# A change to a kernel

A Trainium2 kernel in raw Bass. Each change is traced through the code before it is run; then its result is given, and at the end why.

## The inputs

From the reference program:

~~~python
D_MODEL = 1024
BATCH = 1
SEQ = 1024
DEPTH = 1
CHUNK = 64
LEFT_CHUNKS = 8
BAND = LEFT_CHUNKS + 1
CONV_WIDTH = D_MODEL // 2
CONV_GROUP = 64
CONV_GROUPS = CONV_WIDTH // CONV_GROUP
CONV_K = 3
HEAD_DIM = 64
N_HEADS = (D_MODEL - CONV_WIDTH) // HEAD_DIM
ATTN_WIDTH = N_HEADS * HEAD_DIM
MIX_WIDTH = CONV_WIDTH + ATTN_WIDTH
IN_COLS = 3 * CONV_WIDTH + 3 * ATTN_WIDTH
REL_CLIP = 128
REL_TABLE = (CHUNK - 1) + REL_CLIP + 1
D_FF = 4 * D_MODEL
EPS = 1e-6
NEG_INF = -1e30
kernel_name = "hybrid_conv_chunkattn_block"
_drawn_inputs = setup_inputs
def setup_inputs(seed: int = 0) -> dict:
    key = jax.random.key(seed)
    ks = jax.random.split(key, 16)
    f32 = jnp.float32
    nrm = lambda k, shp, sc: jax.random.normal(k, shp, f32) * sc
    gain = lambda k, shp: 1.0 + 0.01 * jax.random.normal(k, shp, f32)
    return {
        "x": jax.random.normal(ks[0], (BATCH, SEQ, D_MODEL), f32),
        "norm_mix_g": gain(ks[1], (DEPTH, D_MODEL)),
        "w_in": nrm(ks[2], (DEPTH, D_MODEL, IN_COLS), D_MODEL ** -0.5),
        "conv_w": nrm(ks[3], (DEPTH, CONV_K, CONV_WIDTH), CONV_K ** -0.5),
        "conv_b": nrm(ks[4], (DEPTH, CONV_WIDTH), 0.01),
        "q_norm_g": gain(ks[5], (DEPTH, HEAD_DIM)),
        "k_norm_g": gain(ks[6], (DEPTH, HEAD_DIM)),
        "rel_bias": nrm(ks[7], (DEPTH, N_HEADS, REL_TABLE), 0.1),
        "conv_out_g": gain(ks[8], (DEPTH, CONV_WIDTH)),
        "attn_out_g": gain(ks[9], (DEPTH, ATTN_WIDTH)),
        "w_out": nrm(ks[10], (DEPTH, MIX_WIDTH, D_MODEL), MIX_WIDTH ** -0.5),
        "norm_mlp_g": gain(ks[11], (DEPTH, D_MODEL)),
        "w_mlp_in": nrm(ks[12], (DEPTH, D_MODEL, D_FF), D_MODEL ** -0.5),
        "w_mlp_out": nrm(ks[13], (DEPTH, D_FF, D_MODEL), D_FF ** -0.5),
    }
def setup_inputs(seed=0):
    import zlib
    import numpy as np
    out = dict(_drawn_inputs(seed))
    spreads = {}
    factors = {'norm_mix_g': 3.826,
     'conv_b': 64.0,
     'q_norm_g': 8.0,
     'k_norm_g': 8.0,
     'conv_out_g': 58.037,
     'attn_out_g': 56.689,
     'norm_mlp_g': 36.648,
     'rel_bias': 5.814}
    for name, (base, spread) in spreads.items():
        noise = np.random.default_rng([zlib.crc32(name.encode()), seed]).standard_normal(out[name].shape)
        drawn = base * np.exp(spread * noise) if base else spread * noise
        out[name] = __import__('jax').numpy.asarray(drawn.astype(out[name].dtype))
    for name, factor in factors.items():
        out[name] = (out[name] * factor).astype(out[name].dtype)
    return out
~~~

## The kernel

This version passes the check below. Parts that the changes do not touch are left out, as marked.

~~~python
import concourse.bass as bass
from concourse import mybir
from contextlib import ExitStack
F32 = mybir.dt.float32
F32R = mybir.dt.float32r
ALU = mybir.AluOpType
ACT = mybir.ActivationFunctionType
AX = mybir.AxisListType
P = 128
SEQ = 1024
DM = 1024
FF = 4 * DM
CHUNK = 64
LEFT = 8
CW = DM // 2
HD = 64
NHEAD = CW // HD
NTAB = 192
CLIP = 128
EPS = 1e-6
NEG = -1e30
NT = SEQ // P
KD = DM // P
HALF = 512
NH2 = SEQ // HALF
NPAIR = CW // P
PAIR = P // HD
MAXB = LEFT * CHUNK // P + 1
BANDW = MAXB * P
UNITS = NT * PAIR
FT = 4
NFB = FF // (FT * P)
REVW = BANDW + P - 1
VARY = BANDW - 2 * P
SKEW = REVW - VARY
PASSES = ((0, 0), (0, 1), (1, 0))
HI, LO = 0, 1
CBASE = {"q": 3 * CW, "k": 4 * CW, "v": 5 * CW, "C": CW, "H": 2 * CW, "B": 0}
ORDER = ("q", "k", "v", "C", "H", "B")
NW = len(ORDER)
NSLOT = 3
def build(nc, x, norm_mix_g, w_in, conv_w, conv_b, q_norm_g, k_norm_g, rel_bias,
          conv_out_g, attn_out_g, w_out, norm_mlp_g, w_mlp_in, w_mlp_out, out):
    ctx = ExitStack()
    with ctx:
        BASE = 16512
        KB = 1024
        RA, RB, RC, RD, RE = (BASE + KB * o for o in (0, 64, 96, 128, 192))
        def plan(at):
            cur = [at]
            def put(name, shape, dt):
                size = 4
                for n in shape[1:]:
                    size *= n
                t = nc.alloc_sbuf_tensor_at(name, list(shape), dt, offset=cur[0])
                cur[0] += (size + 31) // 32 * 32
                return t
            return put, cur
# ... lines 59 to 83 left out
        WO_EARLY = NSLOT
        kT = put("kT", [P, 2, SEQ], F32R)
        V = put("V", [P, NT, PAIR, 2, HD], F32R)
# ... lines 87 to 116 left out
        def col(t):
            c = (t + NT // 2) % NT * P
            return slice(c, c + P)
        W0, W1_, W2_, CB, CG, AG = range(6)
        PJ = ctx.enter_context(nc.psum_tensor("PJ", [P, 2, HALF], F32))
        SC = ctx.enter_context(nc.psum_tensor("SC", [P, 2 * HALF], F32))
        PT = ctx.enter_context(nc.psum_tensor("PT", [P, 2 * HALF], F32))
        OB = ctx.enter_context(nc.psum_tensor("OB", [P, HALF], F32))
        SS = ctx.enter_context(nc.psum_tensor("SS", [P, HALF], F32))
        UP, UQ = OB[:, 0:2 * P].rearrange("p (b c) -> p b c", b=2), OB[:, 2 * P:4 * P]
        MM2BANK = [SC[:, 0:HALF], SC[:, HALF:2 * HALF], PT[:, 0:HALF], PT[:, HALF:2 * HALF], OB[:, :], SS[:, :]]
        revd = nc.dram_tensor("revd", [NHEAD, REVW], F32, kind="Internal").ap()
        skewd = nc.dram_tensor("skewd", [NHEAD, P, SKEW], F32, kind="Internal").ap()
# ... lines 130 to 140 left out
        s = {n: ctx.enter_context(nc.semaphore(n)) for n in names}
        PRIMED = 3
        def wait_alone(eng, sem, value):
            eng.wait_ge(sem, value)
            eng.sem_inc(s["passed"], 1)
        x_in = [ctx.enter_context(nc.semaphore(f"x_in{i}")) for i in range(NT)]
        raw_in = [ctx.enter_context(nc.semaphore(f"raw_in{i}")) for i in range(2)]
        wor_in = [ctx.enter_context(nc.semaphore(f"wor_in{i}")) for i in range(KD)]
        xr_in = [ctx.enter_context(nc.semaphore(f"xr_in{i}")) for i in range(NT)]
# ... lines 150 to 154 left out
        N_B = NPAIR * NW
        RAW_B = N_B // 2
        G = 2 * NW
        D_ORDER = (("w1", 0), ("w1", 1), ("w2", 0), ("w2", 1), ("w1", 2), ("w2", 2), ("w1", 3), ("w2", 3))
        ND = len(D_ORDER)
        block = ctx.enter_context(nc.Block())
        @block.sync
        def _(sp):
            def load_in(it, w, more=0):
                cols = bass.ds(it * P + (CBASE[ORDER[w]] + more * P), P)
                sp.dma_start(raw_k[:, w % 2], w_in_t[:, :, cols]).then_inc(raw_in[w % 2], 16)
            for t in range(NT):
                sp.dma_start(xin[:, t, :], x_t[:, t, :]).then_inc(x_in[t], 16)
                if t == 0:
                    sp.dma_start(gB[:, :], bass.AP(norm_mix_g.tensor, 0, [[0, P], [1, DM]])).then_inc(s["g_in"], 16)
                if t in (1, 3):
                    load_in(0, t // 2)
            for i, g in enumerate((q_norm_g, k_norm_g)):
                for r in range(PAIR):
                    sp.dma_start(gqk[r * HD:(r + 1) * HD, i:i + 1], g.rearrange("o d -> d o"),
                                 allow_slow_non_contiguous=True).then_inc(s["prm_in"], 16)
            for j, g in ((W0, conv_w[0, 0]), (W1_, conv_w[0, 1]), (W2_, conv_w[0, 2]), (CB, conv_b[0]),
                         (CG, conv_out_g[0]), (AG, attn_out_g[0])):
                sp.dma_start(prm_all[:, j, :], g.rearrange("(i p) -> p i", p=P),
                             allow_slow_non_contiguous=True).then_inc(s["prm_in"], 16)
            sp.wait_ge(s["rev_built"], 3)
            sp.dma_start(revd, rev[:, :]).then_inc(s["rev_out"], 16)
            with sp.Fori(1, NPAIR) as nxt:
                for w in range(2, NW + 2):
                    sp.wait_ge(s["w_ready"], nxt * NW + (w - 1 - NW))
                    load_in(nxt, w % NW, -1 if w < NW else 0)
            for w in range(2, NW):
                sp.wait_ge(s["w_ready"], (NPAIR - 1) * NW + w - 1)
                load_in(NPAIR - 1, w)
            sp.wait_ge(s["proj_done"], PRIMED + (NPAIR - 1) * G + 9)
            for k in range(KD):
                sp.dma_start(woraw[:, 2 * k:2 * k + 2, 0:HALF],
                             w_out[0, k * P:(k + 1) * P, :].rearrange("p (a c) -> p a c", a=2)).then_inc(wor_in[k], 16)
            def load_mlp(b, j, more=0):
                kind, f = D_ORDER[j]
                f += more * FT
                if kind == "w1":
                    sp.dma_start(raw_k[:, j % 2], w1_t[:, :, bass.ds(b * (FT * P) + f * P, P)]).then_inc(raw_in[j % 2], 16)
                else:
                    sp.dma_start(raw[:, j % 2, :], w_mlp_out[0, bass.ds(b * (FT * P) + f * P, P), :]).then_inc(raw_in[j % 2], 16)
            for j in range(2):
                sp.wait_ge(s["w_ready"], N_B - 1 + j)
                load_mlp(0, j)
            sp.wait_ge(s["mix_done"], 1)
            for t in range(NT):
                sp.dma_start(h[:, t, :], x_t[:, t, :]).then_inc(xr_in[t], 16)
            sp.dma_start(gB[:, :], bass.AP(norm_mlp_g.tensor, 0, [[0, P], [1, DM]])).then_inc(s["g_again"], 16)
            with sp.Fori(2, NFB + 1) as nxt:
                for j in range(2, ND + 2):
                    sp.wait_ge(s["w_ready"], nxt * ND + (N_B + j - 1 - 2 * ND))
                    load_mlp(nxt, j % ND, -2 if j < ND else -1)
            for j in range(2, ND):
                sp.wait_ge(s["w_ready"], N_B + (NFB - 1) * ND + j - 1)
                load_mlp(NFB - 1, j)
            for t in range(NT):
                sp.wait_ge(s["acc_done"], (NFB - 1) * 2 * NT + 2 * (t + 1))
                sp.dma_start(out_t[:, t, :], h[:, t, :]).then_inc(s["out_written"], 16)
            sp.wait_ge(s["out_written"], 16 * NT)
        @block.gpsimd
        def _(pool):
            nc.gpsimd.memset(ident[:, :], 0.0).then_inc(s["consts"], 1)
            pool.wait_ge(s["consts"], 1)
            nc.gpsimd.affine_select(out=ident[:, :], in_=ident[:, :], compare_op=ALU.not_equal, fill=1.0, base=0,
                                    pattern=[[-1, P]], channel_multiplier=1).then_inc(s["consts"], 1)
            with pool.Fori(0, NPAIR) as it:
                for w in range(NW):
                    sl = w % NSLOT
# ... lines 227 to 242 left out
                    nc.gpsimd.tensor_copy(hi, src).then_inc(s["whi_done"], 1)
                    pool.wait_ge(s["whi_done"], b * ND + (N_B + j + 1))
                    nc.gpsimd.tensor_tensor(lo, src, hi.bitcast(F32), ALU.subtract).then_inc(s["w_ready"], 1)
        GROUPS = (("q", 0), ("k", 0), ("v", 0), ("q", 1), ("k", 1), ("v", 1),
                  ("C", 0), ("H", 0), ("B", 0), ("C", 1), ("H", 1), ("B", 1))
        QKGROUP = (0, 1, 3, 4)
        TURN = (-1, 0, 2, 3, 4, 6)
        OTURN = (5, 9)
        LAST_OTURN = 7
        NLEAD = 4
        REST = (G - NLEAD) * 3 * KD
        FILL = (15,) * 12 + (12,) * 4
        FILL_LAST = (14,) * 13 + (10, 0, 0)
        def half(n):
            return slice(n * HALF, (n + 1) * HALF)
        def zbuf(n):
            return n % 2 if n < 4 else 2
        def keys(u):
            return min(u // 2 + 1, MAXB)
        def score_at(u):
            return P if keys(u) == MAXB else 0
        @block.scalar
        def _(act):
            act.sem_inc(s["ss_read"], 2)
            act.dma_start(rb[:, :], rel_bias[0]).then_inc(s["rel_in"], 16)
            act.wait_ge(s["masks_ok"], 3)
            act.activation(osd[:, 0:1], eps[:, 0:1], ACT.Sqrt).then_inc(s["act_warm"], 1)
            def x_stats(t):
                act.wait_ge(x_in[t], 16)
                if t:
                    act.wait_ge(s["ssx_done"], t)
                act.activation(junk[:, :], xin[:, t, :], ACT.Square, accum_out=ssx[:, t:t + 1]).then_inc(s["ssx_done"], 1)
                act.wait_ge(s["ssx_done"], t + 1)
                act.activation(sdx[:, t:t + 1], ssx[:, t:t + 1], ACT.Sqrt, bias=eps[:, 0:1],
                               scale=1.0 / DM).then_inc(s["sdx_done"], 1)
            def x_hi(t):
                act.wait_ge(s["tr_done"], t + 1)
                act.activation(actT[:, HI, :, t * P:(t + 1) * P],
                               (SC, PT)[t % 2][:, :].rearrange("p (k c) -> p k c", c=P), ACT.Copy).then_inc(s["xhi_done"], 1)
# ... lines 282 to 285 left out
            def squares(it, n, src):
                act.activation(sq[:, zbuf(n)], src, ACT.Square).then_inc(s["sq_done"], 1)
                act.activation(sqh[:, n % 2], src, ACT.Square).then_inc(s["sqh_done"], 1)
            def take(it, n):
                if n >= 2:
                    act.wait_ge(s["qklo_done"], it * 4 + (n - 1))
                g = QKGROUP[n]
                act.wait_ge(s["proj_done"], it * G + (PRIMED + g + 1))
                act.activation(zs[:, n % 2], PJ[:, g % 2], ACT.Copy).then_inc(s["zs_done"], 1)
                squares(it, n, PJ[:, g % 2])
            def deviation(it, n):
                act.wait_ge(s["ones_done"], it * 6 + (n + 1))
                act.activation(sq[:, zbuf(n)], SS[:, :], ACT.Sqrt, bias=eps[:, 0:1], scale=1.0 / HD).then_inc(s["ss_read"], 1)
            def qk_hi(it, n):
                act.wait_ge(s["zn_done"], it * 4 + (n + 1))
                act.activation((qT, kT)[n % 2][:, HI, half(n // 2)], zs[:, n % 2], ACT.Copy).then_inc(s["hi_done"], 1)
            def v_copy(it, n):
                g = 2 + 3 * n
                act.wait_ge(s["proj_done"], it * G + (PRIMED + g + 1))
                act.activation(vT[:, :], PJ[:, g % 2], ACT.Copy).then_inc(s["vcopy_done"], 1)
            def v_hi(it, n):
                act.wait_ge(s["vt_done"], it * 2 + (n + 1))
                act.activation(V[:, 4 * n:4 * n + 4, :, HI],
                               PT[:, HALF:SEQ].rearrange("p (t a d) -> p t a d", t=4, a=PAIR), ACT.Copy
                               ).then_inc(s["vhi_done"], 1)
            def c_copy(it, n):
                g = 6 + 3 * n
                act.wait_ge(s["proj_done"], it * G + (PRIMED + g + 1))
                if n:
                    act.wait_ge(s["u_done"], it * 2 + 1)
                act.activation(cs[:, :], PJ[:, g % 2], ACT.Copy).then_inc(s["cs_done"], 1)
            def exps(it, u):
                L = P * keys(u)
                act.wait_ge(s["sm_done"], it * UNITS + (u + 1))
                act.activation(prob[:, u % 2, 0:L], prob[:, u % 2, 0:L], ACT.Exp, bias=negm[:, u:u + 1], scale=-1.0,
                               accum_out=esum[:, u:u + 1]).then_inc(s["exp_done"], 1)
            def pt_hi(it, u):
                L = P * keys(u)
                act.wait_ge(s["pt_done"], it * UNITS + (u + 1))
                act.activation(pT[:, HI, 0:L], PT[:, 0:L], ACT.Copy).then_inc(s["pthi_done"], 1)
            def o_dev(it, g):
                act.wait_ge(s["oss_done"], it * 2 + (g + 1))
                act.activation(osd[:, :], oss[:, :], ACT.Sqrt, bias=eps[:, 0:1], scale=1.0 / HD).then_inc(s["osd_done"], 1)
            def o_store(it, g):
                act.wait_ge(s["ot_done"], it * 2 + (g + 1))
                act.activation(ymix[:, 4 * g:4 * g + 4, bass.ds(it + NPAIR, 1), :].rearrange("p t o c -> p t (o c)"),
                               SS[:, :].rearrange("p (t c) -> p t c", c=P), ACT.Copy,
                               scale=prm[:, AG:AG + 1]).then_inc(s["ss_read"], 1)
            def bias_load(it):
                for lo, hi, c0 in ((0, HD, 0), (HD, P, CHUNK)):
                    c1 = BANDW - CHUNK if lo == 0 else BANDW
                    act.dma_start(bias[lo:hi, :, c0:VARY],
                                  bass.AP(revd.tensor, it * (PAIR * REVW), [[0, hi - lo], [REVW, PAIR], [1, VARY - c0]])
                                  ).then_inc(s["bias_in"], 16)
                    act.dma_start(bias[lo:hi, :, VARY:c1],
                                  bass.AP(skewd.tensor, it * (PAIR * P * SKEW) + (lo * (SKEW - 1) + P - 1),
                                          [[SKEW - 1, hi - lo], [P * SKEW, PAIR], [1, c1 - VARY]])
                                  ).then_inc(s["bias_in"], 16)
            def ym_hi(t):
                act.activation(actT[:, HI, :, col(t)], ymix[:, t], ACT.Copy).then_inc(s["ymhi_done"], 1)
            def wo_hi(k):
                act.wait_ge(wor_in[k], 16)
                act.activation(wo[:, k, HI, :].rearrange("p (a c) -> p a c", a=2), woraw[:, 2 * k:2 * k + 2, 0:HALF], ACT.Copy
                               ).then_inc(s["wohi_done"], 1)
            def iteration(it, last):
                exps(it, 0)
                for u in range(UNITS):
# ... lines 353 to 376 left out
                        c_copy(it, 1)
                    if u == 11:
                        deviation(it, 4)
                    if u == 12:
                        o_store(it, 0)
                    if u == 13:
                        act.wait_ge(s["y_done"], it * 2 + 2)
                        squares(it, 5, zs[:, 2])
                    if u == 14 and not last:
                        take(it + 1, 0)
                    if u == 15:
                        deviation(it, 5)
                    if u == 14 and last:
                        act.wait_ge(s["proj_done"], PRIMED + NPAIR * G)
                        ym_hi(0)
                        wo_hi(0)
                if not last:
                    deviation(it + 1, 0)
                    take(it + 1, 1)
                    bias_load(it + 1)
                    qk_hi(it + 1, 0)
                    deviation(it + 1, 1)
                    o_dev(it, 1)
                    v_copy(it + 1, 0)
                    qk_hi(it + 1, 1)
                    v_hi(it + 1, 0)
                    o_store(it, 1)
                else:
                    ym_hi(1)
                    wo_hi(1)
                    wo_hi(2)
                    act.wait_ge(s["pv_done"], NPAIR * UNITS)
                    wo_hi(3)
                    o_dev(it, 1)
                    wo_hi(4)
                    o_store(it, 1)
                    act.wait_ge(s["znc_done"], 2 * NPAIR)
                    act.activation(osd[:, 0:1], eps[:, 0:1], ACT.Copy).then_inc(s["mix_done"], 1)
                    for k in range(5, KD):
                        wo_hi(k)
            act.wait_ge(s["rev_out"], 16)
            act.dma_start(skewd, bass.AP(revd.tensor, VARY, [[REVW, NHEAD], [0, P], [1, SKEW]])).then_inc(s["skew_out"], 16)
            take(0, 0)
            x_hi(NT - 2)
            x_hi(NT - 1)
            take(0, 1)
            deviation(0, 0)
            qk_hi(0, 0)
            deviation(0, 1)
            v_copy(0, 0)
            act.wait_ge(s["skew_out"], 16)
            bias_load(0)
            v_hi(0, 0)
            qk_hi(0, 1)
            with act.Fori(0, NPAIR - 1) as it:
                iteration(it, False)
            iteration(NPAIR - 1, True)
            def hn_hi(t):
                act.wait_ge(s["tr_done"], NT + t + 1)
                act.activation(actT[:, HI, :, col(t)],
                               (PT, SC)[t % 2][:, :].rearrange("p (k c) -> p k c", c=P), ACT.Copy).then_inc(s["xhi_done"], 1)
            for t in range(NT):
                act.wait_ge(s["hadd_done"], 2 * t + 2)
                act.wait_ge(s["ym_ready"], t + 1)
                act.activation(ymix[:, t].rearrange("p k c -> p (k c)"), h[:, t, :], ACT.Square,
                               accum_out=ssx[:, t:t + 1]).then_inc(s["ssx_done"], 1)
                act.wait_ge(s["ssx_done"], NT + t + 1)
                act.activation(sdx[:, t:t + 1], ssx[:, t:t + 1], ACT.Sqrt, bias=eps[:, 0:1],
                               scale=1.0 / DM).then_inc(s["sdx_done"], 1)
                if t + 2 < NT:
                    ym_hi(t + 2)
                if t >= 1:
                    hn_hi(t - 1)
            hn_hi(NT - 1)
            with act.Fori(0, NFB) as b:
                def h_relu(g):
                    act.wait_ge(s["mm1_done"], b * (2 * FT) + (PRIMED + g + 1))
                    act.activation(relu[:, g % 2], PJ[:, g % 2], ACT.Relu).then_inc(s["relu_done"], 1)
                def h_hi(g):
                    act.wait_ge(s["hsq_done"], b * (2 * FT) + (g + 1))
                    act.activation(hid[:, HI, g // 2, half(1 - g % 2)], hsq[:, g % 2], ACT.Copy
                                   ).then_inc(s["hhi_done"], 1)
                for g in range(2 * FT):
# ... lines 460 to 462 left out
        def _(dve):
# ... lines 464 to 477 left out
            def x_scale(t):
                dve.wait_ge(s["sdx_done"], t + 1)
                vec.reciprocal(rsx[:, t:t + 1], sdx[:, t:t + 1]).then_inc(s["rsx_done"], 1)
                dve.wait_ge(s["rsx_done"], t + 1)
                vec.scalar_tensor_tensor(xin[:, t, :], xin[:, t, :], rsx[:, t:t + 1], gB[:, :],
                                         ALU.mult, ALU.mult).then_inc(s["xs_done"], 1)
            def lo_part(t, cols, banks=(SC, PT)):
                vec.tensor_tensor(actT[:, LO, :, cols], banks[t % 2][:, :].rearrange("p (k c) -> p k c", c=P),
                                  actT[:, HI, :, cols].bitcast(F32), ALU.subtract).then_inc(s["xlo_done"], 1)
# ... lines 487 to 492 left out
            def squares_lo(it, n):
                dve.wait_ge(s["sqh_done"], it * 6 + (n + 1))
                vec.tensor_tensor(sql[:, n % 2], sq[:, zbuf(n)], sqh[:, n % 2].bitcast(F32), ALU.subtract
                                  ).then_inc(s["sql_done"], 1)
            def inverse(it, n, part=None, extra=0):
                b = zbuf(n)
                c = slice(0, HALF) if part is None else slice(part * (HALF // 2), (part + 1) * (HALF // 2))
                if part != 1:
                    dve.wait_ge(s["ss_read"], it * 8 + (TURN[n] + 3 + extra))
                op = vec.reciprocal(sq[:, b, c], sq[:, b, c])
                if part != 0:
                    op.then_inc(s["rs_done" if n < 4 else "rsc_done"], 1)
            def qk_scale(it, n):
                dve.wait_ge(s["rs_done"], it * 4 + (n + 1))
                vec.scalar_tensor_tensor(zs[:, n % 2], zs[:, n % 2], gqk[:, n % 2:n % 2 + 1], sq[:, n % 2],
                                         ALU.mult, ALU.mult).then_inc(s["zn_done"], 1)
            def qk_lo(it, n):
                dst = (qT, kT)[n % 2]
                dve.wait_ge(s["hi_done"], it * 4 + (n + 1))
                vec.tensor_tensor(dst[:, LO, half(n // 2)], zs[:, n % 2], dst[:, HI, half(n // 2)].bitcast(F32),
                                  ALU.subtract).then_inc(s["qklo_done"], 1)
            def conv_gate(it, n):
                g = 7 + 3 * n
                dve.wait_ge(s["proj_done"], it * G + (PRIMED + g + 1))
                dve.wait_ge(s["cs_done"], it * 2 + (n + 1))
                dve.wait_ge(s["halo_done"], it * 2 + (n + 1))
                vec.tensor_tensor(ub[:, 2:HALF + 2], PJ[:, g % 2], cs[:, :], ALU.mult).then_inc(s["u_done"], 1)
# ... lines 520 to 539 left out
            def conv_out(it, n):
                g = 8 + 3 * n
                dve.wait_ge(s["proj_done"], it * G + (PRIMED + g + 1))
                vec.tensor_tensor(zs[:, 2], PJ[:, g % 2], zs[:, 2], ALU.mult).then_inc(s["y_done"], 1)
            def conv_scale(it, n):
                dve.wait_ge(s["rsc_done"], it * 2 + (n + 1))
                vec.scalar_tensor_tensor(ymix[:, 4 * n:4 * n + 4, bass.ds(it, 1), :].rearrange("p t o c -> p t (o c)"),
                                         zs[:, 2].rearrange("p (t c) -> p t c", c=P), prm[:, CG:CG + 1],
                                         sq[:, 2].rearrange("p (t c) -> p t c", c=P), ALU.mult, ALU.mult
                                         ).then_inc(s["znc_done"], 1)
            def v_lo(it, n):
                dve.wait_ge(s["vhi_done"], it * 2 + (n + 1))
                t = slice(4 * n, 4 * n + 4)
                vec.tensor_tensor(V[:, t, :, LO], PT[:, HALF:SEQ].rearrange("p (t a d) -> p t a d", t=4, a=PAIR),
                                  V[:, t, :, HI].bitcast(F32), ALU.subtract).then_inc(s["vlo_done"], 1)
            def scores(it, u):
                L = P * keys(u)
                wait_alone(dve, s["sc_done"], it * UNITS + (u + 1))
                c0 = score_at(u)
                vec.tensor_tensor_reduce(out=prob[:, u % 2, 0:L], in0=SC[:, c0:c0 + L], in1=bias[:, u % 2, BANDW - L:BANDW],
                                         scale=-1.0, scalar=3.0e38, op0=ALU.add, op1=ALU.min,
                                         accum_out=negm[:, u:u + 1]).then_inc(s["sm_done"], 1)
            def pt_lo(it, u):
                L = P * keys(u)
                dve.wait_ge(s["pthi_done"], it * UNITS + (u + 1))
                vec.tensor_tensor(pT[:, LO, 0:L], PT[:, 0:L], pT[:, HI, 0:L].bitcast(F32), ALU.subtract
                                  ).then_inc(s["ptlo_done"], 1)
            def u_sum(it, u):
                dve.wait_ge(s["pv_done"], it * UNITS + (u + 1))
                if u >= 2:
                    dve.wait_ge(s["uq_done"], it * UNITS + (u - 1))
                vec.tensor_reduce(uT[:, u % 2], UP.rearrange("p b c -> p c b"), AX.X, ALU.add
                                  ).then_inc(s["us_done"], 1)
            og = on[:, :, :].rearrange("p g (u d) -> p g u d", d=HD)
            def o_sum(it, j):
                dve.wait_ge(s["uq_done"], it * UNITS + 2 * (j + 1))
                vec.tensor_reduce(og[:, j // 4, 2 * (j % 4):2 * (j % 4) + 2], UQ.rearrange("p (u a d) -> p u d a", u=2, a=2),
                                  AX.X, ALU.add).then_inc(s["oq_done"], 1)
            def per_unit(a):
                return a[:, :].rearrange("p (u o) -> p u o", o=1).broadcast_to([P, 8, HD])
            def o_scale(it, g):
                dve.wait_ge(s["exp_done"], it * UNITS + 8 * (g + 1))
                vec.reciprocal(orl[:, :], esum[:, 8 * g:8 * g + 8]).then_inc(s["rl_done"], 1)
                dve.wait_ge(s["rl_done"], it * 2 + (g + 1))
                dve.wait_ge(s["oq_done"], it * (UNITS // 2) + 4 * (g + 1))
                vec.tensor_tensor(og[:, g], og[:, g], per_unit(orl), ALU.mult).then_inc(s["osc_done"], 1)
                dve.wait_ge(s["osc_done"], it * 2 + (g + 1))
                vec.tensor_tensor(osq[:, :], on[:, g], on[:, g], ALU.mult).then_inc(s["osq_done"], 1)
                dve.wait_ge(s["osq_done"], it * 2 + (g + 1))
                vec.tensor_reduce(oss[:, :], osq[:, :].rearrange("p (u d) -> p u d", d=HD), AX.X, ALU.add
                                  ).then_inc(s["oss_done"], 1)
            def o_norm(it, g):
                dve.wait_ge(s["osd_done"], it * 2 + (g + 1))
                vec.reciprocal(ors[:, :], osd[:, :]).then_inc(s["ors_done"], 1)
                dve.wait_ge(s["ors_done"], it * 2 + (g + 1))
                vec.tensor_tensor(og[:, g], og[:, g], per_unit(ors), ALU.mult).then_inc(s["on_done"], 1)
            def ym_lo(t):
                dve.wait_ge(s["ymhi_done"], t + 1)
                vec.tensor_tensor(actT[:, LO, :, col(t)], ymix[:, t], actT[:, HI, :, col(t)].bitcast(F32), ALU.subtract
                                  ).then_inc(s["ym_ready"], 1)
            def wo_lo(k):
                dve.wait_ge(s["wohi_done"], k + 1)
                vec.tensor_tensor(wo[:, k, LO, :].rearrange("p (a c) -> p a c", a=2), woraw[:, 2 * k:2 * k + 2, 0:HALF],
                                  wo[:, k, HI, :].rearrange("p (a c) -> p a c", a=2).bitcast(F32), ALU.subtract
                                  ).then_inc(s["wo_ready"], 1)
            def extras(it, at, last):
# ... lines 606 to 640 left out
                if at == "11b":
                    inverse(it, 4, 0)
                if at == "12a":
                    inverse(it, 4, 1)
                if at == "12b":
                    conv_scale(it, 0)
                if at == "11b":
                    conv_gate(it, 1)
                if at == "12b":
                    conv_tap(it, 1, 0)
                if at == "13a":
                    conv_tap(it, 1, 1)
                    conv_tap(it, 1, 2)
                if at == "13b":
                    conv_out(it, 1)
                if at == "14a":
                    squares_lo(it, 5)
                if at == "14b" and last:
                    ym_lo(0)
                if at == "15a":
                    if last:
                        wo_lo(0)
                    else:
                        squares_lo(it + 1, 0)
                if at == "15b":
                    inverse(it, 5)
                    conv_scale(it, 1)
            def iteration(it, last):
                dve.wait_ge(s["ss_read"], it * 8 + 4)
                vec.tensor_copy(prm[:, :], prm_all[:, :, bass.ds(it, 1)].rearrange("p a o -> p (a o)")).then_inc(s["prm_ready"], 1)
                vec.memset(ub[:, 0:2], 0.0).then_inc(s["halo_done"], 1)
                dve.wait_ge(s["bias_in"], it * 64 + 64)
                scores(it, 0)
                for u in range(UNITS):
                    if u % 2 and u >= 3:
                        o_sum(it, (u - 3) // 2)
                    if u + 1 < UNITS:
                        scores(it, u + 1)
                    if u >= 1:
                        u_sum(it, u - 1)
                    extras(it, f"{u}a", last)
                    pt_lo(it, u)
                    extras(it, f"{u}b", last)
                if not last:
                    inverse(it + 1, 0, 0)
                    u_sum(it, UNITS - 1)
                    squares_lo(it + 1, 1)
                    inverse(it + 1, 0, 1)
                    qk_scale(it + 1, 0)
                    o_sum(it, UNITS // 2 - 1)
                    o_scale(it, 1)
                    inverse(it + 1, 1)
                    qk_scale(it + 1, 1)
                    qk_lo(it + 1, 0)
                    o_norm(it, 1)
                    qk_lo(it + 1, 1)
                    v_lo(it + 1, 0)
                else:
                    u_sum(it, UNITS - 1)
                    ym_lo(1)
                    wo_lo(1)
                    wo_lo(2)
                    o_sum(it, UNITS // 2 - 1)
                    o_scale(it, 1)
                    wo_lo(3)
                    o_norm(it, 1)
                    for k in range(4, KD):
                        wo_lo(k)
            dve.wait_ge(s["masks_ok"], 3)
            squares_lo(0, 0)
            for t in (NT - 2, NT - 1):
                dve.wait_ge(s["xhi_done"], t + 1)
                lo_part(t, slice(t * P, (t + 1) * P))
            dve.wait_ge(s["prm_in"], 16 * 10)
            vec.tensor_scalar(gqk[:, 0:1], gqk[:, 0:1], HD ** -0.5, None, ALU.mult).then_inc(s["prm_g"], 1)
            dve.wait_ge(s["prm_g"], 1)
            squares_lo(0, 1)
            inverse(0, 0, extra=1)
            qk_scale(0, 0)
            inverse(0, 1, extra=1)
            qk_scale(0, 1)
            qk_lo(0, 0)
            v_lo(0, 0)
            qk_lo(0, 1)
            with dve.Fori(0, NPAIR - 1) as it:
                iteration(it, False)
            iteration(NPAIR - 1, True)
            for t in range(NT):
                dve.wait_ge(xr_in[t], 16)
                for a in range(2):
                    if t == NT - 1 and a == 1:
                        dve.wait_ge(s["mm2_done"], 1)
                    else:
                        dve.wait_ge(s["proj_done"], PRIMED + G * NPAIR + 2 * t + a + 1)
                    vec.tensor_tensor(h[:, t, half(a)], SC[:, half(a)] if t == 1 else PJ[:, a], h[:, t, half(a)], ALU.add).then_inc(s["hadd_done"], 1)
                if t + 2 < NT:
                    ym_lo(t + 2)
                if t == 0:
                    dve.wait_ge(s["g_again"], 16)
                dve.wait_ge(s["sdx_done"], NT + t + 1)
                vec.reciprocal(rsx[:, t:t + 1], sdx[:, t:t + 1]).then_inc(s["rsx_done"], 1)
                dve.wait_ge(s["rsx_done"], NT + t + 1)
                vec.scalar_tensor_tensor(ymix[:, t].rearrange("p k c -> p (k c)"), h[:, t, :], rsx[:, t:t + 1], gB[:, :],
                                         ALU.mult, ALU.mult).then_inc(s["xs_done"], 1)
                if t >= 1:
                    dve.wait_ge(s["xhi_done"], NT + t)
                    lo_part(t - 1, col(t - 1), (PT, SC))
            dve.wait_ge(s["xhi_done"], 2 * NT)
            lo_part(NT - 1, col(NT - 1), (PT, SC))
            with dve.Fori(0, NFB) as b:
                def h_square(g):
                    dve.wait_ge(s["relu_done"], b * (2 * FT) + (g + 1))
                    vec.scalar_tensor_tensor(hsq[:, g % 2], PJ[:, g % 2], 0.0, relu[:, g % 2], ALU.max, ALU.mult
                                             ).then_inc(s["hsq_done"], 1)
                def h_lo(g):
                    dve.wait_ge(s["hhi_done"], b * (2 * FT) + (g + 1))
                    c = half(1 - g % 2)
                    vec.tensor_tensor(hid[:, LO, g // 2, c], hsq[:, g % 2], hid[:, HI, g // 2, c].bitcast(F32),
                                      ALU.subtract).then_inc(s["hlo_done"], 1)
# ... lines 760 to 768 left out
        def _(pe):
# ... lines 770 to 773 left out
            def x_transpose(t):
                pe.wait_ge(s["xs_done"], t + 1)
                if t >= 2:
                    pe.wait_ge(s["xlo_done"], t - 1)
                bank = (SC, PT)[t % 2]
                for k in range(KD):
                    last = nc.tensor.transpose(bank[:, k * P:(k + 1) * P], xin[:, t, k * P:(k + 1) * P], ident[:, :])
                last.then_inc(s["tr_done"], 1)
# ... lines 782 to 800 left out
            def sum_squares(it, n, extra=0):
                pe.wait_ge(s["sql_done"], it * 6 + (n + 1))
                pe.wait_ge(s["ss_read"], it * 8 + (TURN[n] + 2 + extra))
                mm(SS[:, :], ones[:, :], sqh[:, n % 2], start=True, stop=False)
                mm(SS[:, :], ones[:, :], sql[:, n % 2], start=False, stop=True).then_inc(s["ones_done"], 1)
            def score(it, u):
                t, hh = u // 2, u % 2
                nb = keys(u)
                hp = slice(hh * HD, (hh + 1) * HD)
                if u in (0, 8):
                    pe.wait_ge(s["qklo_done"], it * 4 + (2 if u == 0 else 4))
                if u:
                    pe.wait_ge(s["sm_done"], it * UNITS + u)
                at = score_at(u)
                k0 = (t - nb + 1) * P - at
                for c0, c1 in ((at, min(HALF, at + nb * P)), (HALF, at + nb * P)):
                    if c0 < c1:
                        for n, (a, b) in enumerate(PASSES):
                            last = mm(SC[:, c0:c1], qT[hp, a, t * P:(t + 1) * P], kT[hp, b, k0 + c0:k0 + c1],
                                      start=(n == 0), stop=(n == 2))
                last.then_inc(s["sc_done"], 1)
            def prob_transpose(it, u):
                pe.wait_ge(s["exp_done"], it * UNITS + (u + 1))
                if u == 8:
                    pe.wait_ge(s["vlo_done"], it * 2 + 2)
                if u:
                    pe.wait_ge(s["ptlo_done"], it * UNITS + u)
                for j in range(keys(u)):
                    last = nc.tensor.transpose(PT[:, j * P:(j + 1) * P], prob[:, u % 2, j * P:(j + 1) * P], ident[:, :])
                last.then_inc(s["pt_done"], 1)
            def prob_v(it, u):
                t, hh = u // 2, u % 2
                nb = keys(u)
                pe.wait_ge(s["ptlo_done"], it * UNITS + (u + 1))
                if u == 0:
                    pe.wait_ge(s["vlo_done"], it * 2 + 1)
                if u % 2 == 0 and u:
                    pe.wait_ge(s["oq_done"], it * (UNITS // 2) + u // 2)
                for j in range(nb):
                    last = mm(UP,
                              V[:, t - nb + 1 + j, hh].rearrange("p a d -> p (a d)"), pT[:, :, j * P:(j + 1) * P],
                              start=(j == 0), stop=(j == nb - 1))
                last.then_inc(s["pv_done"], 1)
            def u_transpose(it, u):
                pe.wait_ge(s["us_done"], it * UNITS + (u + 1))
                nc.tensor.transpose(UQ[:, u % 2 * P:(u % 2 + 1) * P], uT[:, u % 2], ident[:, :]).then_inc(s["uq_done"], 1)
            def o_transpose(it, g, turn):
                pe.wait_ge(s["on_done"], it * 2 + (g + 1))
                pe.wait_ge(s["ss_read"], it * 8 + (turn + 2))
                for t in range(4):
                    last = nc.tensor.transpose(SS[:, t * P:(t + 1) * P], on[:, g, t * P:(t + 1) * P], ident[:, :])
                last.then_inc(s["ot_done"], 1)
            def w_out_products(t, hf, k):
                for n, (a, b) in enumerate(PASSES):
                    last = mm(SC[:, half(hf)] if t == 1 else PJ[:, hf], actT[:, a, k, col(t)], wo[:, k, b, half(hf)],
                              start=(k == 0 and n == 0), stop=(k == KD - 1 and n == 2))
                if k == KD - 1:
                    last.then_inc(s["mm2_done" if t == NT - 1 and hf else "proj_done"], 1)
            def w_out_both(k, tiles=(0, 1)):
                for t in tiles:
                    if k == 0:
                        pe.wait_ge(s["ym_ready"], t + 1)
                    if t == 0:
                        pe.wait_ge(s["wo_ready"], k + 1)
                    for hf in range(2):
                        w_out_products(t, hf, k)
            def v_transpose(it, n):
                pe.wait_ge(s["vcopy_done"], it * 2 + (n + 1))
                for t in range(4):
                    last = nc.tensor.transpose(PT[:, HALF + t * P:HALF + (t + 1) * P], vT[:, t * P:(t + 1) * P], ident[:, :])
                last.then_inc(s["vt_done"], 1)
            def iteration(it, last):
                n = 0
                def fill(count):
                    nonlocal n
                    for m in range(n, n + count):
                        g = NLEAD + m // (3 * KD)
                        group_product(it + g // G, g % G, m % (3 * KD))
                    n += count
                def extras(at):
                    if at == "1a":
                        sum_squares(it, 2)
                    if at == "4a":
                        sum_squares(it, 3)
                    if at == "4b":
                        v_transpose(it, 1)
                    if at == "10b":
                        sum_squares(it, 4)
                    if at == "11b":
                        o_transpose(it, 0, OTURN[0])
                    if at == "14b":
                        sum_squares(it, 5)
                    if at == "15b" and not last:
                        sum_squares(it + 1, 0)
                score(it, 0)
                for u in range(UNITS):
                    count = (FILL_LAST if last else FILL)[u]
                    if u >= 2:
                        u_transpose(it, u - 2)
                    if u + 1 < UNITS:
                        score(it, u + 1)
                    fill(count // 2)
                    extras(f"{u}a")
                    if u >= 1:
                        prob_v(it, u - 1)
                    prob_transpose(it, u)
                    fill(count - count // 2)
                    extras(f"{u}b")
                if not last:
                    rest = REST + 4 * 3 * KD - n
                    fill(rest - 54)
                    u_transpose(it, UNITS - 2)
                    prob_v(it, UNITS - 1)
                    fill(6)
                    u_transpose(it, UNITS - 1)
                    fill(12)
                    sum_squares(it + 1, 1)
                    fill(18)
                    v_transpose(it + 1, 0)
                    fill(12)
                    o_transpose(it, 1, OTURN[1])
                    fill(6)
                else:
                    assert n == REST
                    w_out_both(0, (0,))
                    u_transpose(it, UNITS - 2)
                    prob_v(it, UNITS - 1)
                    w_out_both(0, (1,))
                    w_out_both(1)
                    u_transpose(it, UNITS - 1)
                    for k in range(2, KD):
                        w_out_both(k)
                        if k == 4:
                            o_transpose(it, 1, LAST_OTURN)
            for t in range(4):
                x_transpose(t)
            pe.wait_ge(s["mask_set"], 3)
            pe.wait_ge(s["xlo_done"], 4)
            for g in (0, 1):
                for r in range(3 * KD):
                    if r in (8, 16):
                        x_transpose(4 + 2 * g + r // 16)
                    group_product(0, g, r, first=True)
                if g:
                    sum_squares(0, 0, 1)
            for r in range(3 * KD):
                group_product(0, 2, r)
            sum_squares(0, 1, 1)
            pe.wait_ge(s["xlo_done"], NT)
            for r in range(3 * KD):
                group_product(0, 3, r)
                if r == 10:
                    v_transpose(0, 0)
            with pe.Fori(0, NPAIR - 1) as it:
                iteration(it, False)
            iteration(NPAIR - 1, True)
            def h_transpose(t):
                pe.wait_ge(s["xs_done"], NT + t + 1)
                if t >= 2:
                    pe.wait_ge(s["xlo_done"], NT + t - 1)
                bank = (PT, SC)[t % 2]
                for k in range(KD):
                    last = nc.tensor.transpose(bank[:, k * P:(k + 1) * P], ymix[:, t, k, :], ident[:, :])
                last.then_inc(s["tr_done"], 1)
            for t in range(2, NT):
                pe.wait_ge(s["ym_ready"], t + 1)
                for hf in range(2):
                    pe.wait_ge(s["hadd_done"], 2 * t - 1 + hf if t > 2 else 1 + hf)
                    for k in range(KD):
                        w_out_products(t, hf, k)
                if t == 2:
# ... lines 972 to 987 left out
                def mm2(t, a, f):
                    for n, (x0, x1) in enumerate(PASSES):
                        last = mm(MM2BANK[2 * (t % 3) + a], hid[:, x0, f, col(t)], w2[:, x1, f, half(a)],
                                  start=(f == 0 and n == 0), stop=(f == FT - 1 and n == 2))
                    if f == FT - 1:
                        last.then_inc(s["mm2_done"], 1)
# ... lines 994 to 1007 left out
_INS = ["x", "norm_mix_g", "w_in", "conv_w", "conv_b", "q_norm_g", "k_norm_g", "rel_bias",
        "conv_out_g", "attn_out_g", "w_out", "norm_mlp_g", "w_mlp_in", "w_mlp_out"]
def kernel(**inputs):
# ... lines 1011 to 1015 left out
    for name in _INS:
        a = np.ascontiguousarray(inputs[name])
        arrays[f"in_{name}"] = a
        args.append(nc.dram_tensor(f"in_{name}", a.shape, mybir.dt.from_np(a.dtype), kind="ExternalInput").ap())
    args.append(nc.dram_tensor("out_0", (1, SEQ, DM), F32, kind="ExternalOutput").ap())
# ... lines 1021 to 1024 left out
~~~

## The check

Each version is built for the chip and then run in the instruction-level simulator with its race detector on. The run must end, and the outputs must be finite and agree with the reference within bounds. A version can fail by a data race, a semaphore race, a deadlock, NaN or inf, wrong values, a read of memory that it has not written, or a refusal by the build. The simulator fills memory that was never written with NaN and refuses most reads of bytes that still belong to an earlier tile.

## Change 1, to the kernel above

~~~diff
--- before.py
+++ after.py
@@ -200,8 +200,13 @@
             for j in range(2):
                 sp.wait_ge(s["w_ready"], N_B - 1 + j)
                 load_mlp(0, j)
-            sp.wait_ge(s["mix_done"], 1)
             for t in range(NT):
+                if t == 0:
+                    sp.wait_ge(s["sc_done"], NPAIR * UNITS)
+                if t == 2:
+                    sp.wait_ge(s["qklo_done"], NPAIR * 4)
+                if t == 3:
+                    sp.wait_ge(s["mix_done"], 1)
                 sp.dma_start(h[:, t, :], x_t[:, t, :]).then_inc(xr_in[t], 16)
             sp.dma_start(gB[:, :], bass.AP(norm_mlp_g.tensor, 0, [[0, P], [1, DM]])).then_inc(s["g_again"], 16)
             with sp.Fori(2, NFB + 1) as nxt:
@@ -252,7 +257,7 @@
         NLEAD = 4
         REST = (G - NLEAD) * 3 * KD
         FILL = (15,) * 12 + (12,) * 4
-        FILL_LAST = (14,) * 13 + (10, 0, 0)
+        FILL_LAST = (15,) * 12 + (6, 6, 0, 0)
         def half(n):
             return slice(n * HALF, (n + 1) * HALF)
         def zbuf(n):
@@ -386,10 +391,13 @@
                         take(it + 1, 0)
                     if u == 15:
                         deviation(it, 5)
-                    if u == 14 and last:
+                    if u == 13 and last:
                         act.wait_ge(s["proj_done"], PRIMED + NPAIR * G)
                         ym_hi(0)
                         wo_hi(0)
+                    if u == 14 and last:
+                        ym_hi(1)
+                        wo_hi(1)
                 if not last:
                     deviation(it + 1, 0)
                     take(it + 1, 1)
@@ -402,18 +410,18 @@
                     v_hi(it + 1, 0)
                     o_store(it, 1)
                 else:
-                    ym_hi(1)
-                    wo_hi(1)
                     wo_hi(2)
                     act.wait_ge(s["pv_done"], NPAIR * UNITS)
                     wo_hi(3)
+                    wo_hi(4)
                     o_dev(it, 1)
-                    wo_hi(4)
+                    wo_hi(5)
                     o_store(it, 1)
                     act.wait_ge(s["znc_done"], 2 * NPAIR)
                     act.activation(osd[:, 0:1], eps[:, 0:1], ACT.Copy).then_inc(s["mix_done"], 1)
-                    for k in range(5, KD):
-                        wo_hi(k)
+                    wo_hi(6)
+                    wo_hi(7)
+                    ym_hi(2)
             act.wait_ge(s["rev_out"], 16)
             act.dma_start(skewd, bass.AP(revd.tensor, VARY, [[REVW, NHEAD], [0, P], [1, SKEW]])).then_inc(s["skew_out"], 16)
             take(0, 0)
@@ -443,8 +451,8 @@
                 act.wait_ge(s["ssx_done"], NT + t + 1)
                 act.activation(sdx[:, t:t + 1], ssx[:, t:t + 1], ACT.Sqrt, bias=eps[:, 0:1],
                                scale=1.0 / DM).then_inc(s["sdx_done"], 1)
-                if t + 2 < NT:
-                    ym_hi(t + 2)
+                if t + 3 < NT:
+                    ym_hi(t + 3)
                 if t >= 1:
                     hn_hi(t - 1)
             hn_hi(NT - 1)
@@ -657,12 +665,14 @@
                     squares_lo(it, 5)
                 if at == "14b" and last:
                     ym_lo(0)
+                    wo_lo(0)
                 if at == "15a":
                     if last:
-                        wo_lo(0)
+                        ym_lo(1)
+                        wo_lo(1)
                     else:
                         squares_lo(it + 1, 0)
-                if at == "15b":
+                if at == "15b" and not last:
                     inverse(it, 5)
                     conv_scale(it, 1)
             def iteration(it, last):
@@ -696,16 +706,17 @@
                     qk_lo(it + 1, 1)
                     v_lo(it + 1, 0)
                 else:
+                    wo_lo(2)
                     u_sum(it, UNITS - 1)
-                    ym_lo(1)
-                    wo_lo(1)
-                    wo_lo(2)
+                    inverse(it, 5)
+                    conv_scale(it, 1)
                     o_sum(it, UNITS // 2 - 1)
                     o_scale(it, 1)
                     wo_lo(3)
                     o_norm(it, 1)
                     for k in range(4, KD):
                         wo_lo(k)
+                    ym_lo(2)
             dve.wait_ge(s["masks_ok"], 3)
             squares_lo(0, 0)
             for t in (NT - 2, NT - 1):
@@ -733,8 +744,8 @@
                     else:
                         dve.wait_ge(s["proj_done"], PRIMED + G * NPAIR + 2 * t + a + 1)
                     vec.tensor_tensor(h[:, t, half(a)], SC[:, half(a)] if t == 1 else PJ[:, a], h[:, t, half(a)], ALU.add).then_inc(s["hadd_done"], 1)
-                if t + 2 < NT:
-                    ym_lo(t + 2)
+                if t + 3 < NT:
+                    ym_lo(t + 3)
                 if t == 0:
                     dve.wait_ge(s["g_again"], 16)
                 dve.wait_ge(s["sdx_done"], NT + t + 1)
@@ -892,6 +903,12 @@
                         sum_squares(it, 5)
                     if at == "15b" and not last:
                         sum_squares(it + 1, 0)
+                    if last:
+                        if at == "15a":
+                            w_out_both(0, (0,))
+                        if at == "15b":
+                            w_out_both(0, (1,))
+                            w_out_both(1, (0,))
                 score(it, 0)
                 for u in range(UNITS):
                     count = (FILL_LAST if last else FILL)[u]
@@ -922,11 +939,9 @@
                     fill(6)
                 else:
                     assert n == REST
-                    w_out_both(0, (0,))
                     u_transpose(it, UNITS - 2)
                     prob_v(it, UNITS - 1)
-                    w_out_both(0, (1,))
-                    w_out_both(1)
+                    w_out_both(1, (1,))
                     u_transpose(it, UNITS - 1)
                     for k in range(2, KD):
                         w_out_both(k)
~~~

### Trace

1. The diff, hunk by hunk.
- SP reload of `h`: the single `mix_done` wait is split. Tiles 0 and 1 go behind `sc_done` ≥ 64, tile 2 behind `qklo_done` ≥ 16, tiles 3 to 7 and `gB` behind `mix_done` ≥ 1.
- `FILL_LAST` is redistributed.
- ACT, last pair: `ym_hi(0)`, `wo_hi(0)` move to u=13, `ym_hi(1)`, `wo_hi(1)` to u=14. Touches `actT` HI, `ymix`, `wo`, `woraw`, `proj_done`.
- ACT tail: `wo_hi(5)` moves before `o_store`; `ym_hi(2)` is added.
- ACT h loop: `ym_hi(t + 3)`.
- DVE extras: `wo_lo(0)` at "14b", `ym_lo(1)`, `wo_lo(1)` at "15a"; `inverse(it, 5)`, `conv_scale(it, 1)` leave "15b" on the last pair.
- DVE tail: reordered, `ym_lo(2)` added.
- DVE h loop: `ym_lo(t + 3)`.
- PE extras: `w_out_both` at "15a" (PJ banks) and "15b" (SC, PJ).
- PE tail: `w_out_both(1, (1,))` only.

2. Fill count. REST = 8·24 = 192; 15·12 + 6 + 6 = 192, so the assert holds. Fill index m maps to group 4 + m//24. Group 11 (B, half 1) is m = 168..191. After u=11 n = 180, after u=12 n = 186. At u=13 `fill(3)` precedes `prob_transpose(13)` and `fill(3)` follows it. The last products, and so `proj_done` = 3 + 48 = 51, are still issued after `prob_transpose(13)`.

3. Does ACT's wait `proj_done` ≥ 51 at u=13 close a cycle? It stands after `act.wait_ge(s["y_done"], it * 2 + 2)`. `conv_out(it, 1)` at "13b" increments `y_done` only after waiting `proj_done` ≥ 36 + 3 + 11 + 1 = 51. The new wait is therefore already met when reached and adds no edge.

4. `ym_hi(0)` at u=13 reads `ymix[:, 0]` and overwrites `actT` HI at `col(0)` = columns 512..639. The projections that read `actT` are complete by `proj_done` 51. The writers of `ymix` tiles 0..3 for pair 3 are `o_store(it, 0)` at u=12 on ACT and `conv_scale(it, 0)` at "12b" on DVE. `conv_scale` precedes `conv_out` on DVE, with three `conv_tap` calls between, and ACT waited on `y_done`. For `o_store`, the `ss_read` count of pair 3 starts from 2 primed + 24: DVE waits `ss_read` only up to `inverse(3, 4)`, 24 + 4 + 3 = 31, and `o_store(3, 0)` is increment 32. The first wait on 32 is `sum_squares(it, 5)` at PE "14b": 24 + 6 + 2 = 32.

5. Is ACT's own write by `o_store(3, 0)` then ordered before the read in `ym_hi(0)`? In the old code `ym_hi(0)` stood at u=14 with only the `proj_done` wait, also before anything downstream of PE "14b" reached ACT: `pt_hi(14)` waits `pt_done` 63, which precedes "14b". So no wait on value 32 ordered it there either, and this alone settles nothing. What orders it is the chain through a later ACT instruction. In ACT's u=13 step the unprinted head holds `exps`/`pt_hi`. The Trainium skill, "PSUM — Partial Sum Buffer", states that the ScalarE queue is strict FIFO. `pt_hi(13)`, issued after `o_store` at u=12, raises `pthi_done` to 62; `pt_lo(13)` waits for it, then `conv_out` at "13b" raises `y_done` to 8, which ACT waits for directly before `ym_hi(0)`. The round trip through DVE separates write and read. The place of `pt_hi` in lines 353 to 376 is left out.

6. `wo_hi(0)` at u=13, `wo_hi(1)` at u=14, `wo_hi(5)` earlier. Each waits `wor_in[k]` for its source. The destination `wo[:, k]` shares bytes by the allocation plan: `WO_EARLY = NSLOT` and the `pv_done` wait before `wo_hi(3)` indicate that k < 3 lies on weight slots and k ≥ 3 on attention buffers. k = 0, 1 come after `proj_done` 51, which ends all reads of the weight slots. `wo_hi(4)` still follows the `pv_done` wait. `wo_hi(5)` previously followed `o_store(it, 1)` and `znc_done` ≥ 8; it now follows only `pv_done` 64 and `o_dev` (`oss_done` 8). `conv_scale(3, 1)` precedes `o_scale` on DVE, so `zs`, `sq` readers are behind `oss_done`. `on` is still in use by `o_norm` and `o_transpose`; whether `wo[:, 5]` overlaps it depends on the plan, which is left out.

7. DVE: `ym_lo(0)` waits `ymhi_done` 1, `wo_lo(0)` waits `wohi_done` 1, both raised at ACT u=13. `ym_lo(1)`, `wo_lo(1)` at "15a" need ACT u=14, which needs `pt_done` 63 and possibly `exps(15)` with `sm_done` 64; `scores(15)` is issued at DVE u=14. All precede, no cycle.

8. PE "15a": `w_out_both(0, (0,))` waits `ym_ready` 1, `wo_ready` 1, both from DVE "14b", which follows `pt_lo(14)`; `prob_transpose(14)` is earlier on PE. It writes PJ[:, 0] and PJ[:, 1]. The last readers are `conv_gate(1)` (g=10, bank 0) and `conv_out(1)` (g=11, bank 1), both before `ym_lo(0)` on DVE, and `c_copy(1)` (g=9), which `conv_gate` waited for. `ym_ready` 1 covers them.

9. PE "15b": tile 1 writes SC. Its last reader is `scores(15)`; `prob_transpose(15)` waited `exp_done` 64, behind `sm_done` 64. `ym_ready` 2 and `wo_ready` 2 come from DVE "15a", after `u_sum(14)`, which needs `prob_v(14)`, issued before. `w_out_both(1, (1,))` has no wait, but `w_out_both(1, (0,))` waited `wo_ready` 2 earlier. Each of the four groups has its own bank, started at k=0 first and stopped at k=7.

10. Tails. ACT: `deviation(5)` needs `ones_done` from PE "14b"; `wo_hi(2)` is free; DVE `wo_lo(2)`, then `u_sum(15)` on `pv_done` 64. `inverse(3, 5)` waits `ss_read` 33 from `deviation(5)`. `o_sum(7)` needs `u_transpose(15)`, issued before k=2. `o_transpose` after k=4 needs `wo_ready` 5? `wo_lo(4)` follows `o_norm`, which needs `o_dev`, behind `wo_hi(4)`; all reachable. `wo_lo(5)` needs `wo_hi(5)`, which has no PE dependence. `ym_hi(2)` reads tile 2, written long before, and overwrites `col(2)` = 768..895, unread by tiles 0, 1.

11. h loop: `ym_hi(t + 3)` gives counts 4..8 for tiles 3..7, matching `ym_lo`'s t + 1. Tile 4 is read at t=1, after `o_store(1)` and `znc_done` 8. `hn_hi(t − 1)` writes `col(t − 1)`, a different range.

12. The reload of `h`. `sc_done` 64 marks the last read of `qT`, `kT`; their DVE writes end at `qklo_done` 16, which `score(8)` waited for. So the wait at t=2 is already implied by `sc_done` 64 and adds nothing: tile 2 is issued right after `score(15)`, while `exps(15)`, `prob_v`, `squares(5)`, `conv_scale(1)` may still run. One `h` tile is 4 KiB per partition, while `qT` and `kT` are 8 KiB each, so tiles 0 to 2 span 12 KiB of bytes shared under the plan. If they lie over q/k data or `zs[:, 0:2]`, whose last reader is `qk_lo`, they are free; over `zs[:, 2]`, `prob`, `pT` or `V` the DMA races. The placement of `h` is left out.

13. Weighing. The printed lines give consistent counts, no wait cycle and ordered PSUM use. At least two accesses rest on unprinted placement: the `h` tile 0 to 2 DMAs and `wo_hi(5)`. The riskiest is the tile 2 DMA, closed only by `sp.wait_ge(s["qklo_done"], NPAIR * 4)` together with `sc_done`. No fault follows from printed lines; the forecast is a pass, with a data race as the main alternative.

Verdict before the run: it passes the check (chance of passing: 57 in 100).

### Result

The version passed the check.

## Why change 1 passed

A near version deadlocked:

~~~text
DeadlockException: Deadlock detected!
simulate(): machine quiescent with 21 timeline(s) still parked — deadlock:
  core 0 I-1793: parked on SemWait { wait: SyncWait { sync_type: semaphore, id: 132, ant_name: Some("pv_done"), wait_mode: sem_ge_imm, wait_value: Some(63), wait_reg: None }, receive_overhead_ns: 11 }
  core 0 I-207: parked on SemWait { wait: SyncWait { sync_type: semaphore, id: 174, ant_name: Some("mix_done"), wait_mode: sem_ge_imm, wait_value: Some(1), wait_reg: None }, receive_overhead_ns: 0 }
[cut]
~~~

From that version to this one:

~~~diff
--- before.py
+++ after.py
@@ -258,5 +258,5 @@
         REST = (G - NLEAD) * 3 * KD
         FILL = (15,) * 12 + (12,) * 4
-        FILL_LAST = (15,) * 12 + (12, 0, 0, 0)
+        FILL_LAST = (15,) * 12 + (6, 6, 0, 0)
         def half(n):
             return slice(n * HALF, (n + 1) * HALF)
@@ -905,10 +905,9 @@
                         sum_squares(it + 1, 0)
                     if last:
-                        if at == "14b":
+                        if at == "15a":
                             w_out_both(0, (0,))
-                        if at == "15a":
+                        if at == "15b":
                             w_out_both(0, (1,))
-                        if at == "15b":
-                            w_out_both(1)
+                            w_out_both(1, (0,))
                 score(it, 0)
                 for u in range(UNITS):
@@ -943,7 +942,7 @@
                     u_transpose(it, UNITS - 2)
                     prob_v(it, UNITS - 1)
-                    w_out_both(2)
+                    w_out_both(1, (1,))
                     u_transpose(it, UNITS - 1)
-                    for k in range(3, KD):
+                    for k in range(2, KD):
                         w_out_both(k)
                         if k == 4:
~~~

The tight spot is PE's new `w_out_both(0, (1,))`, which waits `ym_ready` ≥ 2 inside the last iteration. That count comes from `ym_lo(1)` at DVE "15a", which stands after `u_sum(it, 14)` in DVE's stream, and `u_sum` waits `pv_done` ≥ 3·16 + 15 = 63. Increment 63 is `prob_v(it, 14)`, which PE issues in step u=15 after `extras("15a")` and before `extras("15b")`.

The near version called `w_out_both(0, (1,))` at "15a". PE stopped on `ym_ready` 2 ahead of `prob_v(it, 14)`, and DVE stopped on `pv_done` ahead of `ym_lo(1)`. The message shows I-1793 parked on `pv_done` 63, and `u_sum(it, 14)` of the last pair is the only printed wait with that value; the PE line is cut. I-207 on `mix_done` 1 is likely SP, downstream, since ACT waits `pv_done` ≥ 64 before raising it.

This version holds through `if at == "15b": w_out_both(0, (1,))`, with `w_out_both(1, (0,))` and its `wo_ready` 2 wait behind it. What remains at "15a" needs only `ym_ready` 1 and `wo_ready` 1 from DVE "14b", which depend on `prob_v(it, 13)` and `prob_transpose(it, 14)`, both already issued.

The rule comes from the code: a wait holds its engine's stream, so it must not precede an instruction that its producer depends on. The cycle would also hang a chip (not run).

The trace in hindsight. Step 9 decided it: it placed `ym_ready` 2 and `wo_ready` 2 after `u_sum(14)`, which needs `prob_v(14)`, issued before "15b". That is the cycle the near version closed. Step 10 is false in one clause: `wo_hi(5)` does depend on PE, since it stands behind ACT's wait on `pv_done` ≥ 64 and behind `o_dev(it, 1)`, which needs `u_transpose(it, 15)` through `o_sum` and `o_scale`. PE issues both before it waits on `wo_ready` 6, so no cycle follows.

Steps 6 and 12 rested on the left-out allocation plan, and step 6 inferred the place of `wo` from `WO_EARLY`; step 5 rested on the left-out place of `pt_hi`. The pass settles, for the simulator's race detector only, the `h` tile 0 to 2 DMAs, the earlier `wo_hi(5)` and `ym_hi(0)` after `o_store(3, 0)`; a chip was not run.

To carry over. When work that carries a semaphore wait is moved earlier in one engine's stream in raw Bass, find the producer of that count, list the waits ahead of it in its own stream, and check that the moved engine has already issued the instructions those waits need.
